# A change to a kernel

A Trainium2 kernel in raw Bass. Each change is traced through the code before it is run; then its result is given, and at the end why.

## The inputs

From the reference program:

~~~python
D_MODEL = 1024
BATCH = 1
SEQ = 512
DEPTH = 2
HEAD_DIM = 64
ATTN_W = D_MODEL // 2
N_Q_HEADS = ATTN_W // HEAD_DIM
N_KV_HEADS = N_Q_HEADS // 4
GQA_GROUP = N_Q_HEADS // N_KV_HEADS
KV_W = N_KV_HEADS * HEAD_DIM
CONV_W = D_MODEL // 4
CONV_HEADS = CONV_W // HEAD_DIM
CONV_K = 3
FFT_W = D_MODEL // 4
FFT_GROUP_DIM = 64
FFT_GROUPS = FFT_W // FFT_GROUP_DIM
MIX_W = ATTN_W + CONV_W + FFT_W
IN_SIZES = (ATTN_W, KV_W, KV_W, ATTN_W, CONV_W, CONV_W, CONV_W, CONV_W, FFT_W, FFT_W)
IN_W = sum(IN_SIZES)
GRID_W = 64
ROPE_THETA = 10000.0
ROPE_HALF = HEAD_DIM // 2
Q_BLOCK = 128
RMS_EPS = 1e-6
LN_EPS = 1e-5
DEEPNORM_ALPHA = (2 * DEPTH) ** 0.25
DEEPNORM_BETA = (8 * DEPTH) ** -0.25
ADA_SCALE = 0.1
N_EVEN = (DEPTH + 1) // 2
N_ODD = DEPTH // 2
D_FF = 2816
FFN_RES = 0.5
NORM_EPS = 1e-6
CHUNK = 64
CONV_W_2 = 4
GLA_HEADS = 4
GLA_DK = 64
GLA_DV = 128
GLA_LORA = 16
GLA_GATE_NORM = 16.0
GLA_QK = GLA_HEADS * GLA_DK
GLA_V = GLA_HEADS * GLA_DV
GDN_HEADS = 4
GDN_DK = 128
def setup_inputs(seed=0):
    out = dict(first_inputs(seed))
    for name, value in second_inputs(seed + 1).items():
        if name != "x":
            out[name + "_2"] = value
    return out
def setup_inputs(seed=0):
    import zlib
    import numpy as np
    out = dict(_drawn_inputs(seed))
    spreads = {}
    factors = {'b_ada': 4.133,
     'q_gain': 8.0,
     'k_gain': 8.0,
     'rwkv_a0_2': 3.509,
     'rwkv_k_k_2': 12.143,
     'rwkv_ln_w_2': 2.96,
     'rwkv_ln_b_2': 6.693,
     'lru_ba_2': 64.0,
     'lru_bx_2': 45.066,
     'lru_conv_b_2': 3.206}
    for name, (base, spread) in spreads.items():
        noise = np.random.default_rng([zlib.crc32(name.encode()), seed]).standard_normal(out[name].shape)
        drawn = base * np.exp(spread * noise) if base else spread * noise
        out[name] = __import__('jax').numpy.asarray(drawn.astype(out[name].dtype))
    for name, factor in factors.items():
        out[name] = (out[name] * factor).astype(out[name].dtype)
    return out
~~~

## The kernel

This version passes the check below. Parts that the changes do not touch are left out, as marked.

~~~python
from contextlib import ExitStack
import numpy as np
import concourse.bass as bass
from concourse import mybir
F32 = mybir.dt.float32
F32R = mybir.dt.float32r
ALU = mybir.AluOpType
ACT = mybir.ActivationFunctionType
AX_X = mybir.AxisListType.X
P = 128
D = 1024
T = 512
# ... lines 13 to 16 left out
CH = 64
NCH = T // CH
# ... lines 19 to 23 left out
RING_BANKS = 6
# ... lines 25 to 34 left out
GLR_ROW, DA_ROW, DB_ROW, EG_ROW, ED_ROW = 0, 32, 64, 0, 96
LX0, LY0, R0, RK0, RV0, WA0, GL0, N_ODD = 0, 4, 0, 4, 8, 12, 13, 22
U_LX, U_LY, U_WA, U_K, U_R, U_V, U_GL = 0, 4, 8, 9, 13, 17, 21
# ... lines 38 to 87 left out
    def signal(step=None):
# ... lines 89 to 98 left out
def write_program(nc, known, x_in, w_k, w_d0, w_d1, w_ada, vec_in, cst_in, small_in, dft_in, out):
    with ExitStack() as ctx:
# ... lines 101 to 116 left out
        GATE = sb("silu_gate", [P, 4, T])
        RSTD = sb("rstd", [P, 2, T])
        MOD = sb("modulation", [P, 2, 24])
        STAT = sb("softmax_stats", [P, 4, 32])
        LRUV = sb("lru_vectors", [P, 16])
        STATE = sb("state", [P, 4 * P])
        PS = [ctx.enter_context(nc.psum_tensor(f"bank{i}", [P, T], F32)) for i in range(8)]
# ... lines 124 to 128 left out
        tile_copied = sem("tile_copied")
# ... lines 130 to 133 left out
        pe_signal, pe_so_far, pe_done = step_counter("pe", sem("pe_steps"), known, seen)
        act_signal, act_so_far, act_done = step_counter("act", sem("act_steps"), known, seen)
        dve_signal, dve_so_far, dve_done = step_counter("dve", sem("dve_steps"), known, seen)
        def v(name, j=0):
            return VEC[:, VCOL[name] + j:VCOL[name] + j + 1]
# ... lines 139 to 141 left out
        def tile(i):
            return BIG[:, i, :]
        def by_tt(ap):
            return ap.rearrange("p (t c) -> p t c", t=TT)
        def by_chunk(ap):
            return ap.rearrange("p (n c) -> p n c", c=CH)
        def mask4(name):
            return cst(name).unsqueeze(1).broadcast_to([P, TT, P])
        def mask_chunks(name):
            return cst(name + "c").unsqueeze(1).broadcast_to([P, 4, CH])
        def col(tt, w=P):
            return slice(tt * w, tt * w + w)
        def loaded(u):
            return w_loaded[u % SLOTS], 16 * (u // SLOTS + 1)
        COUNT = {name: count for name, count, _ in STREAM}
        COPIED, n_copied = {}, 0
        for name, count, _ in STREAM:
# ... lines 159 to 161 left out
        def dense_bank(name, j):
            if name.startswith("firstout"):
                return PS[(1, 2, 3, 4, 5, 0)[j % 6]]
            if name == "mixout1":
                return PS[1 + j % 6]
# ... lines 167 to 173 stand in the diff
        def cumulated(j):
            return tile((12, 23)[j % 2])
        def probs(p, s):
            return GATE[:, s, :] if p % 2 else tile(22 + s)
        FFN_GROUPS = []
        for q, half in enumerate(HALVES):
# ... lines 180 to 183 left out
        def ffn_bank(*group):
            return PS[ffn_group(*group) % RING_BANKS]
# ... lines 186 to 195 left out
        INV = {"gdn": ([tile(i) for i in (17, 18, 19, 20)], [tile(i) for i in (41, 42, 43, 24)],
                       [tile(i) for i in (4, 5, 6, 7)], [tile(21), tile(12)], [tile(22), tile(23)])}
        KEYED = [tile(i) for i in (32, 33, 34, 35)]
# ... lines 199 to 205 stand in the diff
        def mask_heads(name):
            return cst(name + "c").unsqueeze(1).broadcast_to([P, 8, CH])
        def token_head(base, tt, r, j, s):
            return tile(base + j)[r:r + CH, tt * P + CH * s:tt * P + CH * s + CH]
# ... lines 210 to 213 left out
        def _(sp):
# ... lines 215 to 220 left out
            def load(u, kind, at):
                if u >= SLOTS:
                    sp.wait_ge(unit_split, u - SLOTS + 1)
                sp.dma_start(RING[:, u % SLOTS:u % SLOTS + 1, 0:WIDTH[kind]],
                             views[kind][:, at:at + 1, :]).then_inc(w_loaded[u % SLOTS], 16)
# ... lines 226 to 240 left out
        def _(pool):
            for l in range(DEPTH):
                pool.wait_ge(tile_copied, COPIED[f"first{l}"] + N_FIRST)
                pool.dma_start(BIG[:, 32:40, :], dft_in).then_inc(dft_in_s, 16)
        @block.tensor
        def _(pe):
            def mm(o, lhsT, rhs, start=True, stop=True):
                return pe.matmul(o, lhsT, rhs, start=start, stop=stop, skip_group_check=True)
            def step(ins, *name):
                ins.then_inc(*pe_signal(name if len(name) > 1 else name[0]))
# ... lines 251 to 292 left out
            def project(name):
                u0, c0 = UNIT0[name], COPIED[name]
                for j in range(LEAD):
                    if c0 + j >= RING_BANKS:
                        pe.wait_ge(tile_copied, c0 + j - RING_BANKS + 1)
                leading_units(u0, [dense_bank(name, j)[:] for j in range(LEAD)], name)
                for j in range(LEAD, COUNT[name]):
                    pe.wait_ge(unit_split, u0 + j + 1)
                    if c0 + j >= RING_BANKS:
                        pe.wait_ge(tile_copied, c0 + j - RING_BANKS + 1)
# ... lines 303 to 317 left out
            def token_major(name, t0, n, bank):
                for t in range(n):
                    pe.wait_ge(tile_copied, COPIED[name] + t0 + t + 1)
# ... lines 321 to 323 left out
            def first_block(l):
                name = f"first{l}"
                u0, c0 = UNIT0[name], COPIED[name]
                def part(j, a, b):
                    o, wh, wl = dense_bank(name, j)[:], WH[:, (u0 + j) % SPLIT, :], WL[:, (u0 + j) % SPLIT, :]
                    if a == 0:
                        pe.wait_ge(unit_split, u0 + j + 1)
                        if j >= FILLING + 2:
                            pe.wait_ge(tile_copied, c0 + j - 1)
                        elif FILLING > j >= 4:
                            pe.wait_ge(tile_copied, c0 + j - 3)
# ... lines 335 to 358 left out
                def fill(p, i):
                    at = 4 * p + i
# ... lines 361 to 375 left out
                def turn(p, s):
# ... lines 377 to 379 left out
                    else:
                        pe.wait_ge(tile_copied, c0 + FILLING)
# ... lines 382 to 393 left out
                def fourier_mix():
                    pe.wait_ge(consts_in, 64)
                    pe.wait_ge(tile_copied, c0 + FU0 + 1)
# ... lines 397 to 399 left out
                def fourier_features(tt):
                    if tt == 0:
                        pe.wait_ge(*act_done("fmix", l))
                    elif tt == 1:
                        pe.wait_ge(tile_copied, c0 + N_FIRST)
# ... lines 405 to 448 left out
                u0, c0 = UNIT0[name], COPIED[name]
# ... lines 450 to 464 left out
                for j in range(LEAD, KT):
                    pe.wait_ge(unit_split, u0 + j + 1)
                    if j >= 6:
                        pe.wait_ge(tile_copied, c0 + j - 5)
# ... lines 469 to 534 left out
            def linear_attention():
                m = "gla"
                pe.wait_ge(tile_copied, COPIED["mix0"] + N_EVEN)
# ... lines 538 to 576 left out
            def delta_rule():
# ... lines 578 to 621 left out
                for c in range(NCH):
                    r, tt = CH * (c % 2), c // 2
                    if c:
                        pe.wait_ge(*dve_done("dstate", c - 1))
                        for h in range(4):
                            ins = mm(PS[0][:, col(h)], INV[m][1][h][:, col(tt)], STATE[:, col(h)])
                        step(ins, "dws", c)
                        for h in range(4):
                            mm(PS[4 + h][:, col(c, CH)], STATE[:, col(h)], tile(13 + h)[:, col(c, CH)],
                               start=(c == 1), stop=False)
                    pe.wait_ge(*dve_done("dv", c))
                    if c < NCH - 1:
# ... lines 634 to 643 left out
            def odd_projection():
                name = "mix1"
                u0, c0 = UNIT0[name], COPIED[name]
                def part(j, a, b):
# ... lines 648 to 654 stand in the diff
                    if b == KT:
                        ins.then_inc(unit_used, 1)
                def lru_gates(j):
                    pe.wait_ge(*dve_done("lconv", j))
                    if j:
                        pe.wait_ge(*act_done("lgate", j - 1))
                    else:
                        pe.wait_ge(*act_done("sd", ("pre", name)))
                    mm(PS[6][:], SMALL[:, SCOL["lwa"] + j * P:SCOL["lwa"] + (j + 1) * P], tile(8 + j))
# ... lines 664 to 675 stand in the diff
                    step(ins, "kk2")
                def key_roots(j):
                    pe.wait_ge(*dve_done("krstd"))
                    if j >= 2:
                        pe.wait_ge(*dve_done("kk", j - 2))
                    step(mm(PS[6 + j % 2][:], cst("pick")[:, col(j)], tile(22)), "kroot", j)
# ... lines 682 to 702 stand in the diff
                    elif j == 18:
                        key_roots(2)
                        key_roots(3)
            def rwkv():
                def matrices(tt):
                    if tt:
                        pe.wait_ge(*dve_done("rmasked", tt - 1))
                    for bank, left in ((0, 28), (2, 4)):
                        for j in range(4):
                            for c in (2 * tt, 2 * tt + 1):
                                r = CH * (c % 2)
                                for s in range(2):
                                    f = slice(CH * s, CH * s + CH)
                                    ins = mm(PS[bank + s][r:r + CH, col(j)].rearrange("p (x c) -> p x c", x=2),
# ... lines 717 to 725 stand in the diff
                def each_matrix():
                    for j in range(4):
                        for s in range(2):
                            for r in (0, CH):
                                yield j, s, r, hc(2 * j + s)
                def key_values(tt):
                    pe.wait_ge(*act_done("rtok", tt, 0))
                    pe.wait_ge(*dve_done("raak", tt))
                    for j, s, r, h in each_matrix():
                        ins = mm(PS[4][r:r + CH, h], GATE[r:r + CH, tt, h], token_head(8, tt, r, j, s))
# ... lines 736 to 759 left out
                def solve(tt):
# ... lines 761 to 766 left out
                    if tt < 2:
                        pe.wait_ge(*act_done("rtok", 3, g))
# ... lines 769 to 780 left out
                def from_state(c):
# ... lines 782 to 785 left out
                    pe.wait_ge(*dve_done("rstate", c - 1))
# ... lines 787 to 821 left out
                def group_norm(tt, stage):
# ... lines 823 to 827 left out
                    elif stage == 1:
# ... lines 829 to 832 left out
                    elif stage == 2:
# ... lines 834 to 845 left out
                def leading(k):
# ... lines 847 to 853 left out
                    for j in range(LEAD):
                        ins = mm(dense_bank("mixout1", j)[:], WH[:, (u0 + j) % SPLIT, col(k)], H[:, KT + k, :],
# ... lines 856 to 867 stand in the diff
                    key_values(tt - 1)
                    tokens(tt)
# ... lines 870 to 891 left out
                for n in range(12):
# ... lines 893 to 895 left out
                    elif n % 3 == 1:
# ... lines 897 to 906 left out
                u0, c0 = UNIT0[name], COPIED[name]
                for j in range(LEAD, KT):
                    pe.wait_ge(unit_split, u0 + j + 1)
                    if j >= 6:
                        pe.wait_ge(tile_copied, c0 + j - 5)
                    elif j == 5:
# ... lines 913 to 938 left out
        def _(act):
            def a(o, i, func, *name, bias=0.0, scale=1.0, chain=True, accum=None):
                extra = {} if accum is None else {"accum_out": accum}
                ins = nc.scalar.activation(o, i, func, bias=bias, scale=scale, **extra)
                ins.then_inc(*act_signal((name if len(name) > 1 else name[0]) if name else None))
                if chain:
                    act.wait_ge(*act_so_far())
# ... lines 946 to 965 left out
            def project(name, dest=None, scale=None):
                u0, c0 = UNIT0[name], COPIED[name]
                for j in range(COUNT[name]):
                    if dest is not None:
# ... lines 970 to 972 left out
                        nc.scalar.activation(tile(dest + j), dense_bank(name, j)[:], ACT.Copy,
                                             scale=1.0 if scale is None else scale(j)).then_inc(tile_copied, 1)
# ... lines 975 to 991 left out
            def first_block(l):
                name = f"first{l}"
                u0, c0 = UNIT0[name], COPIED[name]
                def evict(j, func):
# ... lines 996 to 998 left out
                    nc.scalar.activation(tile(j), dense_bank(name, j)[:], func).then_inc(tile_copied, 1)
# ... lines 1000 to 1018 left out
                for p in range(PAIRS + 1):
# ... lines 1020 to 1029 left out
                    for s in range(2):
                        if p < PAIRS:
# ... lines 1032 to 1035 left out
                            a(probs(p, s), PS[2 * (p % 2) + s][:], ACT.Exp, "exp", l, p, s, bias=STAT[:, 1, w:w + 1],
                              scale=0.125, accum=STAT[:, 2, w:w + 1], chain=False)
# ... lines 1038 to 1082 left out
            def invert(m):
                lt, _, _, _, ps = INV[m[0]]
# ... lines 1085 to 1090 left out
            def linear_attention():
                act.wait_ge(tile_copied, COPIED["mix0"] + N_EVEN)
# ... lines 1093 to 1109 left out
            def delta_rule():
# ... lines 1111 to 1138 left out
                for h in range(4):
                    act.wait_ge(*pe_done("dtok", h))
                    for tt in range(TT):
                        c = tt * P + h
                        cols = tile(23)
                        a(tile(37 + h)[:, col(tt)], PS[h][:, col(tt)], ACT.Copy, scale=STAT[:, 1, 4 * tt + h:4 * tt + h + 1],
                          chain=False)
                        a(tile(29 + h)[:, col(tt)], PS[h][:, col(tt)], ACT.Copy,
                          scale=cols[:, c + ED_ROW:c + ED_ROW + 1], chain=False)
                    for tt in range(TT):
                        c = tt * P + h
                        last = dict(chain=False)
                        name = ("dtok", h) if tt == TT - 1 else ()
                        a(tile(8 + h)[:, col(tt)], PS[4 + h][:, col(tt)], ACT.Copy, *name,
                          scale=tile(23)[:, c + DB_ROW:c + DB_ROW + 1], **last)
# ... lines 1154 to 1161 left out
            def lru_lambda():
                a(LRUV[:, 0:4], v4("lam"), ACT.Abs)
                a(LRUV[:, 0:4], LRUV[:, 0:4], ACT.Exp, "lam", scale=-1.0, chain=False)
            def odd_projection():
                name = "mix1"
                u0, c0 = UNIT0[name], COPIED[name]
                def key_decays(j):
                    act.wait_ge(*dve_done("rcum", j))
                    a(tile(18 + j), cumulated(j), ACT.Exp, scale=DECAY, chain=False)
                    a(cumulated(j), cumulated(j), ACT.Exp, "rexp", j, scale=-DECAY, chain=False)
                def key_gain(j):
                    if j:
                        act.wait_ge(*dve_done("kgated", j - 1))
                    act.wait_ge(*act_done("rgate", j))
                    a(cst("sel"), tile(28 + j), ACT.Identity, "kgain", j, scale=v("ka", j), bias=ONE_LESS_KA[:, j:j + 1],
                      chain=False)
                for j in range(N_ODD):
                    if j > LEAD:
                        high(u0 + j + SPLIT)
                    act.wait_ge(tile_copied, c0 + j + 1)
                    if j < U_LY:
                        a(tile(8 + j), tile(LX0 + j), ACT.Identity, "lconv", j, scale=v("lconv", 12 + j),
                          bias=v("lconvb", j), chain=False)
                    elif j < U_WA:
                        a(GATE[:, j - U_LY, :], tile(LY0 + j - U_LY), ACT.Square, "gelu0", j - U_LY,
                          scale=float(np.sqrt(0.044715)), chain=False)
                    else:
                        if U_K <= j < U_R:
                            act.wait_ge(*dve_done("gelu", j - U_K))
                        elif j == U_R:
                            act.wait_ge(*dve_done("lmult0", 3))
                        elif j == U_V:
# ... lines 1194 to 1205 stand in the diff
                        for i in range(4):
# ... lines 1207 to 1234 stand in the diff
                    elif j >= 18:
                        if j == 18:
                            key_decays(1)
                        elif j >= 20:
# ... lines 1239 to 1242 left out
                for i in range(4):
                    act.wait_ge(*dve_done("ylru", i))
                    a(tile(Y_MIX[1][i]), GATE[:, i, :], ACT.Copy, "ylru", i, chain=False)
                act.wait_ge(*dve_done("shift", U_GL))
                a(tile(GL0), tile(GL0), ACT.Sigmoid, "gsig", chain=False)
            def rwkv():
                for tt in range(TT):
# ... lines 1250 to 1256 stand in the diff
                a(Z[3], PS[4][:], ACT.Copy, "rz", 3, chain=False)
                def output(tt):
                    act.wait_ge(*pe_done("ryc", 2 * tt + 1))
# ... lines 1260 to 1280 left out
                def deviation(tt):
                    act.wait_ge(*pe_done("gvar", tt))
                    a(tile(12)[:, P:2 * P], PS[0][:, 0:P], ACT.Sqrt, "gsd", tt, bias=v("epsg"), chain=False)
# ... lines 1284 to 1291 left out
                for k in range(4):
# ... lines 1293 to 1295 left out
                    elif k == 2:
# ... lines 1297 to 1342 left out
        def _(dve):
            ve = nc.vector
            def d(ins, *name, chain=True, pair=False):
                ins.then_inc(*dve_signal((name if len(name) > 1 else name[0]) if name else None))
                steps, value = dve_so_far()
                if pair:
                    dve.wait_ge(steps, value - 1)
                elif chain:
                    dve.wait_ge(steps, value)
            def stt(o, a, s, b, op0, op1):
                return ve.scalar_tensor_tensor(out=o, in0=a, scalar=s, in1=b, op0=op0, op1=op1)
# ... lines 1354 to 1436 left out
            def first_block(l):
                name = f"first{l}"
                u0, c0 = UNIT0[name], COPIED[name]
# ... lines 1440 to 1450 left out
                for j in range(FILLING):
                    low(u0 + j + SPLIT)
                    if K0 <= j < V0:
                        dve.wait_ge(tile_copied, c0 + j + 1)
# ... lines 1455 to 1470 left out
                def conv(j, part):
                    u, y, w = GATE[:, 3, :], tile(CU[j]), 6 * l + j
                    if part == 0:
                        dve.wait_ge(tile_copied, c0 + CB[j] + 1)
# ... lines 1475 to 1511 left out
            def residual(l):
                for k in range(KT):
                    dve.wait_ge(tile_copied, COPIED[f"firstout{l}"] + k + 1)
                    d(stt(X[:, k, :], X[:, k, :], ALPHA, tile(24 + k), ALU.mult, ALU.add), "res", l, k, chain=False)
                    low(UNIT0[f"firstout{l}"] + k + SPLIT)
            def project_scaled(name):
                u0, c0 = UNIT0[name], COPIED[name]
                for j in range(COUNT[name]):
                    dve.wait_ge(unit_used, u0 + j + 1)
                    ve.tensor_tensor(tile(j), dense_bank(name, j)[:], RSTD[:, 1, :], ALU.mult).then_inc(tile_copied, 1)
# ... lines 1522 to 1562 left out
            def invert(m):
                lt, xs, xts, nts, _ = INV[m[0]]
# ... lines 1565 to 1590 left out
            def linear_attention():
                dve.wait_ge(tile_copied, COPIED["mix0"] + N_EVEN)
# ... lines 1593 to 1604 left out
                for j in range(2):
                    dve.wait_ge(*pe_done("kv", j))
                    for c in range(NCH - 1):
                        kv = PS[4 + 2 * j + c // 4][:, col(c % 4)]
                        last = ("states",) if j == 1 and c == NCH - 2 else ()
# ... lines 1610 to 1620 left out
            def delta_rule():
# ... lines 1622 to 1668 left out
                for c in range(NCH):
# ... lines 1670 to 1675 left out
                    if c < NCH - 1:
                        dve.wait_ge(*pe_done("dupd", c))
                        if c == 0:
                            d(ve.tensor_copy(STATE[:], PS[1][:]), "dstate", c)
                        else:
                            for h in range(4):
                                d(stt(STATE[:, col(h)], STATE[:, col(h)], tile(33 + h)[:, c * CH + CH - 1:c * CH + CH],
                                      PS[1][:, col(h)], ALU.mult, ALU.add), *(("dstate", c) if h == 3 else ()),
                                  chain=(h == 3))
                head_norms("gdn", 4, Y_MIX[0][4:], v("gdnn"), DZ0)
            def lru_lambda():
                dve.wait_ge(*act_done("lam"))
                z, s, s2, acc = (LRUV[:, 4 * i:4 * i + 4] for i in range(4))
                d(ve.tensor_scalar(s, z, 2.0, None, ALU.add))
# ... lines 1690 to 1692 left out
                d(ve.tensor_scalar(acc, s2, 1 / 17, 1 / 15, ALU.mult, ALU.add))
                for n in (13, 11, 9, 7, 5, 3, 1):
                    d(ve.tensor_tensor(acc, acc, s2, ALU.mult))
                    d(ve.tensor_scalar(acc, acc, 1 / n, None, ALU.add))
                d(ve.tensor_tensor(acc, acc, s, ALU.mult))
                d(ve.tensor_scalar(z, v4("lam"), -1.0, 0.0, ALU.mult, ALU.max))
                d(stt(z, acc, 2.0, z, ALU.mult, ALU.add))
                d(ve.tensor_scalar(LRUV[:, 8:12], z, -8.0, None, ALU.mult))
                d(ve.tensor_scalar(LRUV[:, 12:16], z, 8.0, None, ALU.mult), "lam")
            def odd_projection():
                name = "mix1"
                u0, c0 = UNIT0[name], COPIED[name]
                mu = VEC[:, VCOL["mu"]:VCOL["mu"] + 14]
                d(ve.tensor_scalar(KEPT[:, 0:14], mu, -1.0, 1.0, ALU.mult, ALU.add), chain=False)
                d(ve.tensor_scalar(ONE_LESS_KA[:, 0:4], v4("ka"), -1.0, 1.0, ALU.mult, ALU.add))
                def lru_conv(j):
                    dve.wait_ge(*act_done("lconv", j))
                    for lag in range(1, 4):
                        x, y = tile(LX0 + j), tile(8 + j)
                        d(stt(y[:, lag:T], x[:, 0:T - lag], v("lconv", 4 * (3 - lag) + j), y[:, lag:T],
                              ALU.mult, ALU.add), *(("lconv", j) if lag == 3 else ()))
                def gelu_inner(j):
                    dve.wait_ge(*act_done("gelu0", j))
                    g = GATE[:, j, :]
                    d(stt(g, g, 1.0, tile(LY0 + j), ALU.add, ALU.mult), "gelu0", j, chain=False)
# ... lines 1718 to 1729 stand in the diff
                    d(ve.tensor_tensor(m, m, tile(14 + j), ALU.mult))
                    d(ve.tensor_tensor(m, m, tile(8 + j), ALU.mult))
                    d(ve.tensor_tensor_scan(tile(14 + j), tile(18 + j), m, 0.0, ALU.mult, ALU.add), "lscan", j, chain=False)
                def lru_out(j):
# ... lines 1734 to 1740 stand in the diff
                    d(stt(tile(t)[:, 1:T], raw(j)[:, 0:T - 1], v("mu", t), tile(t)[:, 1:T], ALU.mult, ALU.add),
                      "shift", j, chain=False)
                def cumulate(j):
                    dve.wait_ge(*act_done("rgate", j))
                    dve.wait_ge(*pe_done("rlora", 3))
                    dve.wait_ge(*pe_done("kk2"))
                    if j >= 2:
                        dve.wait_ge(*dve_done("rkb", j - 2))
                    d(ve.tensor_tensor_scan(cumulated(j), cst("reset"), tile(18 + j), 0.0, ALU.mult, ALU.add), "rcum", j,
                      chain=False)
                def unit_keys(j):
                    dve.wait_ge(*pe_done("kroot", j))
                    d(stt(tile(24 + j), tile(RK0 + j), v("kk", j), PS[6 + j % 2][:], ALU.mult, ALU.mult), "kk", j, chain=False)
                def decayed(j):
                    k, r, kk, b = tile(RK0 + j), tile(R0 + j), tile(24 + j), tile(28 + j)
# ... lines 1756 to 1760 left out
                    d(stt(tile(14 + j), r, v("rk", j), k, ALU.mult, ALU.mult), "bonus0", j, chain=False)
                    dve.wait_ge(*act_done("rexp", j))
                    d(ve.tensor_copy(STAT[:, 2, 8 * j:8 * j + 8], by_chunk(e)[:, :, CH - 1]), chain=False)
                    kc, ec = by_chunk(kk), by_chunk(e)
                    d(stt(kc[:, :, 1:CH], kc[:, :, 1:CH], -1.0, ec[:, :, 0:CH - 1], ALU.mult, ALU.mult), chain=False)
# ... lines 1766 to 1768 left out
                    d(ve.tensor_tensor(k, k, inverse, ALU.mult), "rkb", j, chain=False)
                for j in range(N_ODD):
                    dve.wait_ge(unit_used, u0 + j + 1)
                    if j < U_WA:
                        o = tile(j)
                    else:
                        o = raw(j)
                        if j >= U_WA + 2:
                            dve.wait_ge(*dve_done("shift", j - 2))
# ... lines 1778 to 1801 stand in the diff
                    elif j == 18:
                        unit_keys(0)
                        unit_keys(1)
                        decayed(0)
                    elif j == 19:
                        cumulate(2)
                        unit_keys(2)
                        unit_keys(3)
                        decayed(1)
                    elif j >= 20:
# ... lines 1812 to 1830 stand in the diff
                    def masked(o, bank, x, name, *step):
                        x4 = PS[bank].rearrange("p (j x c) -> p j x c", j=4, x=2)[:, :, x, :]
                        d(ve.tensor_tensor(o, x4, mask_chunks(name), ALU.mult), *step, chain=False)
                    for s in range(2):
# ... lines 1835 to 1840 stand in the diff
                        masked(BIG[:, 4:8, at], 2 + s, 0, "incl", *(("rmasked", tt) if s else ()))
                def level_mask(tt, b):
# ... lines 1843 to 1845 left out
                def start_inverse(tt):
# ... lines 1847 to 1851 left out
                    d(ve.tensor_tensor(by_head(XT[g]), by_head(NT[g]), mask_heads("ident"), ALU.add), "xt", tt, 0,
                      chain=False)
                def first_level(tt):
# ... lines 1855 to 1858 left out
                    d(ve.tensor_tensor(by_head(XS[g]), by_head(PS[2 * g][:]), mask_heads("ident"), ALU.add), "xs", tt, 0,
# ... lines 1860 to 1864 left out
                def update(tt, b):
                    g = tt % 2
                    if b < LEVELS - 1:
                        dve.wait_ge(*pe_done("xs", tt, b))
                        dve.wait_ge(*dve_done("xs", tt, b - 1))
                        d(ve.tensor_tensor(XS[g], XS[g], PS[2 * g][:], ALU.add), "xs", tt, b, chain=False)
                    dve.wait_ge(*pe_done("xt", tt, b))
                    dve.wait_ge(*dve_done("xt", tt, b - 1))
                    d(ve.tensor_tensor(XT[g], XT[g], PS[2 * g + 1][:], ALU.add), "xt", tt, b, chain=False)
                def add_state(c):
# ... lines 1875 to 1879 left out
                    for s in range(2):
                        z = Z[tt][r, 256 * s:256 * s + 256]
                        d(ve.tensor_tensor(z, z, PS[4 + s][r, 0:256], ALU.add), *(("ruc", c) if s else ()), chain=False)
                def new_state(c):
# ... lines 1884 to 1893 stand in the diff
                                           decay.broadcast_to([P, 4, CH]), ALU.mult))
                for half in range(2):
# ... lines 1896 to 1915 left out
                def group_norm(tt, stage):
# ... lines 1917 to 1920 left out
                    elif stage == 1:
                        dve.wait_ge(*act_done("gsd", tt))
                        d(ve.reciprocal(tile(12)[:, 0:P], tile(12)[:, P:2 * P]), "grstd", tt, chain=False)
                    elif stage == 2:
                        dve.wait_ge(*pe_done("gpick", tt))
                        dve.wait_ge(*dve_done("gcentred", tt))
                        for j in range(4):
                            x = tile(j)[:, col(tt)]
                            d(stt(x, x, v("lnw", j), PS[0][:, col(j)], ALU.mult, ALU.mult),
                              *(("gscaled", tt) if j == 3 else ()), chain=(j == 3))
                        for j in range(4):
                            x = tile(j)[:, col(tt)]
                            d(stt(x, x, v("lnbb", j), tile(14 + j)[:, col(tt)], ALU.add, ALU.add), chain=(j == 3))
# ... lines 1934 to 1976 left out
            for i in range(DEPTH):
# ... lines 1978 to 1989 left out
                for k in range(KT):
                    dve.wait_ge(tile_copied, COPIED[f"mixout{i}"] + k + 1)
# ... lines 1992 to 2005 left out
def _weights(a):
# ... lines 2007 to 2015 left out
    def ffn(i, j):
        at = 0
# ... lines 2018 to 2086 left out
def _constants():
# ... lines 2088 to 2138 left out
    scale = 1.0 / np.sqrt(T * 64.0)
# ... lines 2140 to 2142 left out
def kernel(**inputs):
# ... lines 2144 to 2163 left out
    _, known = program({})
    nc, _ = program(known)
# ... lines 2166 to 2168 left out
~~~

## The check

Each version is built for the chip and then run in the instruction-level simulator with its race detector on. The run must end, and the outputs must be finite and agree with the reference within bounds. A version can fail by a data race, a semaphore race, a deadlock, NaN or inf, wrong values, a read of memory that it has not written, or a refusal by the build. The simulator fills memory that was never written with NaN and refuses most reads of bytes that still belong to an earlier tile.

## Change 1, to the kernel above

~~~diff
--- before.py
+++ after.py
@@ -167,7 +167,7 @@
             if name.startswith("first"):
                 return PS[2 + j % 4] if j < FILLING else PS[6 + j % 2]
             if name == "mix1":
-                return PS[j % RING_BANKS]
+                return PS[j if j < RING_BANKS else (j - RING_BANKS) % 4]
             return PS[(COPIED[name] + j) % RING_BANKS]
         def raw(j):
             return (cst("cos"), cst("sin"))[j % 2]
@@ -199,7 +199,7 @@
         Z = [tile(40), tile(41), cst("sin"), cst("sel")]
         XS, XT = [tile(12), tile(22)], [tile(23), cst("cos")]
         NT, NXS = [GATE[:, 0, :], GATE[:, 1, :]], [GATE[:, 2, :], GATE[:, 3, :]]
-        TOKENS = (8, 36, 18, 24)
+        TOKENS = ((8, 8), (28, 36), (4, 18), (24, 24))
         KEPT, ONE_LESS_KA = MOD[:, 0, :], MOD[:, 1, :]
         def by_head(ap):
             return ap.rearrange("p (h c) -> p h c", c=CH)
@@ -648,7 +648,9 @@
                     o, wh, wl = dense_bank(name, j)[:], WH[:, (u0 + j) % SPLIT, :], WL[:, (u0 + j) % SPLIT, :]
                     if a == 0:
                         pe.wait_ge(unit_split, u0 + j + 1)
-                        if j >= RING_BANKS:
+                        if j >= RING_BANKS + 4:
+                            pe.wait_ge(tile_copied, c0 + j - 3)
+                        elif j >= RING_BANKS:
                             pe.wait_ge(tile_copied, c0 + j - RING_BANKS + 1)
                     for k in range(a, b):
                         ins = product(o, wh[:, col(k)], wl[:, col(k)], H[:, k, :], H[:, KT + k, :], k == 0, k == KT - 1)
@@ -664,12 +666,15 @@
                     step(mm(PS[7][:], SMALL[:, SCOL["lwx"] + j * P:SCOL["lwx"] + (j + 1) * P], tile(8 + j)), "lgate", j)
                 def low_rank(j):
                     pe.wait_ge(*act_done("wtanh"))
-                    pe.wait_ge(*(act_done("rgate", j - 1) if j else act_done("lgate", 3)))
+                    if j:
+                        pe.wait_ge(*act_done("rgate", j - 1))
+                    else:
+                        pe.wait_ge(tile_copied, c0 + RING_BANKS)
                     wa2 = SMALL[:, SCOL["wa2"]:SCOL["wa2"] + 4 * P]
-                    mm(PS[6][:], wa2[0:64, col(j)], tile(WA0)[0:64, :])
-                    step(mm(PS[7][:], wa2[64:128, col(j)], tile(WA0)[64:128, :]), "rlora", j)
+                    mm(PS[4][:], wa2[0:64, col(j)], tile(WA0)[0:64, :])
+                    step(mm(PS[5][:], wa2[64:128, col(j)], tile(WA0)[64:128, :]), "rlora", j)
                 def key_squares():
-                    pe.wait_ge(*act_done("rgate", 3))
+                    pe.wait_ge(*act_done("lgate", 3))
                     for j in range(4):
                         pe.wait_ge(*act_done("kksq", j))
                         ins = mm(PS[6][32 * j:32 * j + 32, :], cst("blk1")[:, 32:96:2], tile(22 + j))
@@ -682,21 +687,21 @@
                 leading_units(u0, [dense_bank(name, j)[:] for j in range(LEAD)], name)
                 for j in range(LEAD, N_ODD):
                     part(j, 0, 4)
-                    if j == 14:
+                    if 7 <= j <= 10:
+                        lru_gates(j - 7)
+                    elif j == 16:
                         low_rank(1)
-                    elif j == 15:
+                    elif j == 17:
                         low_rank(3)
                     part(j, 4, KT)
                     if j == LEAD:
                         rms_of(("pre", name), tile(0), dve_done("sum", name))
-                    if 3 < j <= 7:
-                        lru_gates(j - 4)
-                    elif j == 13:
+                    if j == 14:
+                        key_squares()
+                    elif j == 15:
                         low_rank(0)
-                    elif j == 14:
+                    elif j == 16:
                         low_rank(2)
-                    elif j == 15:
-                        key_squares()
                     elif j == 17:
                         key_roots(0)
                         key_roots(1)
@@ -717,9 +722,11 @@
                                              tile(left + j)[f, col(c, CH)], BIG[f, j:j + 25:24, col(c, CH)])
                         step(ins, "rmat", tt, left)
                 def tokens(tt):
-                    for q, base in enumerate(TOKENS):
+                    for q, (base, _) in enumerate(TOKENS):
                         if tt:
                             pe.wait_ge(*(act_done("rtok", tt - 1, q) if q else act_done("rz", tt - 1)))
+                        else:
+                            pe.wait_ge(*dve_done("bonus", q))
                         for j in range(4):
                             ins = pe.transpose(PS[4 + q][:, col(j)], tile(base + j)[:, col(tt)], cst("ident"))
                         step(ins, "rtok", tt, q)
@@ -856,12 +863,11 @@
                                  start=False, stop=(k == KT - 1))
                         if k == KT - 1:
                             ins.then_inc(unit_used, 1)
-                pe.wait_ge(*dve_done("rkb", 3))
-                matrices(0)
                 for j in range(4):
                     pe.wait_ge(*dve_done("bonus0", j))
                     step(mm(PS[4 + j][:], cst("blk1"), tile(14 + j)), "bonus", j)
-                pe.wait_ge(*dve_done("rprep"))
+                pe.wait_ge(*dve_done("rkb", 3))
+                matrices(0)
                 tokens(0)
                 for tt in range(1, TT):
                     matrices(tt)
@@ -1194,12 +1200,18 @@
                             act.wait_ge(*dve_done("lscan", 3))
                         a(tile(SHIFTED[j]), raw(j), ACT.Copy, "kept", j, scale=KEPT[:, SHIFTED[j]:SHIFTED[j] + 1],
                           chain=False)
-                    if 5 <= j <= 8:
-                        i = j - 5
+                    if 7 <= j <= 10:
+                        i = j - 7
                         act.wait_ge(*pe_done("lgate", i))
                         a(tile(i), PS[6][:], ACT.Sigmoid, bias=v("lba", i), chain=False)
-                        a(tile(14 + i), PS[7][:], ACT.Sigmoid, "lgate", i, bias=v("lbx", i), chain=(j == 8))
+                        a(tile(14 + i), PS[7][:], ACT.Sigmoid, "lgate", i, bias=v("lbx", i), chain=(j == 10))
                     if j == 8:
+                        for i in range(4):
+                            act.wait_ge(*dve_done("gelu0", i))
+                            a(GATE[:, i, :], GATE[:, i, :], ACT.Sigmoid, "gelu", i, scale=float(np.sqrt(8 / np.pi)), chain=False)
+                    if j == 10:
+                        act.wait_ge(*dve_done("shift", U_WA))
+                        a(tile(WA0)[0:64], tile(WA0)[0:64], ACT.Tanh, "wtanh", chain=False)
                         act.wait_ge(*dve_done("lam"))
                         for i in range(4):
                             a(tile(18 + i), tile(i), ACT.Exp, "la", i, scale=LRUV[:, 8 + i:9 + i], chain=False)
@@ -1207,28 +1219,26 @@
                             act.wait_ge(*act_done("la", i))
                             a(tile(i), tile(i), ACT.Tanh, "ltanh", i, scale=LRUV[:, 12 + i:13 + i], chain=False)
                             a(tile(26 + i), tile(18 + i), ACT.Square, "lsq", i, chain=False)
-                        for i in range(4):
-                            act.wait_ge(*dve_done("gelu0", i))
-                            a(GATE[:, i, :], GATE[:, i, :], ACT.Tanh, "gelu", i, scale=float(np.sqrt(2 / np.pi)), chain=False)
-                    if j == 9:
-                        act.wait_ge(*dve_done("shift", U_WA))
-                        a(tile(WA0)[0:64], tile(WA0)[0:64], ACT.Tanh, "wtanh", chain=False)
+                    if j == 12:
                         for i in range(4):
                             act.wait_ge(*dve_done("lmult0", i))
+                            a(tile(26 + i), tile(26 + i), ACT.Relu, "lrelu", i, chain=False)
+                        for i in range(4):
+                            act.wait_ge(*act_done("lrelu", i))
                             a(tile(26 + i), tile(26 + i), ACT.Sqrt, "lmult", i, chain=False)
-                    if 10 <= j <= 13:
-                        i = j - 10
+                    if 11 <= j <= 14:
+                        i = j - 11
                         act.wait_ge(*dve_done("shift", U_K + i))
                         a(tile(22 + i), tile(RK0 + i), ACT.Square, "kksq", i, scale=v("kk", i), chain=False)
-                    if j in (13, 14):
-                        act.wait_ge(*dve_done("lscan", 3))
-                        for i in (2 * j - 26, 2 * j - 25):
-                            act.wait_ge(*pe_done("rlora", i))
-                            a(tile(18 + i), PS[6][:], ACT.Sigmoid, bias=v("w0", i), chain=False)
-                            a(tile(28 + i), PS[7][:], ACT.Sigmoid, "rgate", i, bias=v("a0", i), chain=False)
-                    if j == 15:
+                    if j == 14:
                         act.wait_ge(*pe_done("kk2"))
                         a(tile(22), PS[6][:], ACT.Sqrt, "kksd", bias=v("eps6"), chain=False)
+                    if j in (15, 16):
+                        act.wait_ge(*dve_done("lscan", 3))
+                        for i in (2 * j - 30, 2 * j - 29):
+                            act.wait_ge(*pe_done("rlora", i))
+                            a(tile(18 + i), PS[4][:], ACT.Sigmoid, bias=v("w0", i), chain=False)
+                            a(tile(28 + i), PS[5][:], ACT.Sigmoid, "rgate", i, bias=v("a0", i), chain=False)
                     if j == 17:
                         key_decays(0)
                         key_gain(0)
@@ -1250,7 +1260,7 @@
                     if tt:
                         act.wait_ge(*pe_done("rz", tt - 1))
                         a(Z[tt - 1], PS[4][:], ACT.Copy, "rz", tt - 1, chain=False)
-                    for q, base in enumerate(TOKENS):
+                    for q, (_, base) in enumerate(TOKENS):
                         act.wait_ge(*pe_done("rtok", tt, q))
                         a(BIG[:, base:base + 4, col(tt)], by_tt(PS[4 + q][:]), ACT.Copy, "rtok", tt, q, chain=False)
                 act.wait_ge(*pe_done("rz", 3))
@@ -1718,12 +1728,11 @@
                 def gelu_outer(j):
                     dve.wait_ge(*act_done("gelu", j))
                     g = GATE[:, j, :]
-                    d(stt(g, g, 1.0, tile(LY0 + j), ALU.add, ALU.mult), "gelu", j, chain=False)
+                    d(ve.tensor_tensor(g, g, tile(LY0 + j), ALU.mult), "gelu", j, chain=False)
                 def lru_root(j):
                     dve.wait_ge(*act_done("lsq", j))
                     m = tile(26 + j)
-                    d(stt(m, m, 1.0, tile(j), ALU.add, ALU.mult))
-                    d(ve.tensor_scalar(m, m, 0.0, None, ALU.max), "lmult0", j, chain=False)
+                    d(stt(m, m, 1.0, tile(j), ALU.add, ALU.mult), "lmult0", j, chain=False)
                 def lru_scan(j):
                     dve.wait_ge(*act_done("lmult", j))
                     m = tile(26 + j)
@@ -1734,7 +1743,7 @@
                     dve.wait_ge(*dve_done("lscan", j))
                     dve.wait_ge(*dve_done("gelu", j))
                     g = GATE[:, j, :]
-                    d(stt(g, tile(14 + j), 0.5, g, ALU.mult, ALU.mult), "ylru", j, chain=False)
+                    d(ve.tensor_tensor(g, tile(14 + j), g, ALU.mult), "ylru", j, chain=False)
                 def shift(j):
                     dve.wait_ge(*act_done("kept", j))
                     t = SHIFTED[j]
@@ -1778,24 +1787,29 @@
                     ve.tensor_tensor(o, dense_bank(name, j)[:], RSTD[:, 1, :], ALU.mult).then_inc(tile_copied, 1)
                     if j > LEAD:
                         low(u0 + j + SPLIT)
-                    if 1 <= j <= 4:
-                        lru_conv(j - 1)
-                    if 5 <= j <= 8:
-                        gelu_inner(j - 5)
+                    if 4 <= j <= 7:
+                        lru_conv(j - 4)
+                    if j in (7, 8):
+                        gelu_inner(2 * j - 14)
+                        gelu_inner(2 * j - 13)
                     if j > U_WA:
                         shift(j - 1)
                     if j == 9:
                         for i in range(4):
                             gelu_outer(i)
+                    if j == 11:
+                        for i in range(4):
                             lru_root(i)
-                    if 10 <= j <= 13:
-                        lru_scan(j - 10)
-                    if j in (14, 15):
-                        lru_out(2 * j - 28)
-                        lru_out(2 * j - 27)
-                    if j == 16:
+                    if j in (13, 14):
+                        lru_scan(2 * j - 26)
+                        lru_scan(2 * j - 25)
+                    if j == 15:
                         dve.wait_ge(*act_done("kksd"))
                         d(ve.reciprocal(tile(22), tile(22)), "krstd", chain=False)
+                    if j in (15, 16):
+                        lru_out(2 * j - 30)
+                        lru_out(2 * j - 29)
+                    if j == 16:
                         cumulate(0)
                     elif j == 17:
                         cumulate(1)
@@ -1812,19 +1826,11 @@
                         if j == 20:
                             cumulate(3)
                         decayed(j - 18)
-                last = STAT[:, 2, :].rearrange("p (j c) -> p j c", c=NCH)
                 for j in range(4):
-                    dve.wait_ge(*dve_done("rkb", j))
                     dve.wait_ge(*pe_done("bonus", j))
-                    d(ve.tensor_tensor(tile(14 + j), PS[4 + j][:], tile(RV0 + j), ALU.mult), chain=False)
-                for j in range(4):
-                    at = last[:, j, :].unsqueeze(2).broadcast_to([P, NCH, CH])
-                    d(ve.tensor_tensor(by_chunk(tile(36 + j)), by_chunk(tile(28 + j)), at, ALU.mult), chain=False)
-                    d(ve.tensor_tensor(by_chunk(tile(18 + j)), by_chunk(tile(RK0 + j)), at, ALU.mult),
-                      *(("rprep",) if j == 3 else ()), chain=False)
+                    d(ve.tensor_tensor(tile(14 + j), PS[4 + j][:], tile(RV0 + j), ALU.mult), "bonus", j, chain=False)
                 shift(U_GL)
                 dve.wait_ge(*act_done("ylru", 3))
-                dve.wait_ge(*dve_done("rprep"))
             def rwkv():
                 for tt in range(TT):
                     dve.wait_ge(*pe_done("rmat", tt, 4))
@@ -1835,6 +1841,7 @@
                         masked(by_head(GATE[:, tt, 256 * s:256 * s + 256]), 2 + s, 1, "strict", *(("raak", tt) if s else ()))
                     for s in range(2):
                         masked(by_head(KEYED[tt][:, 256 * s:256 * s + 256]), s, 1, "strict")
+                    dve.wait_ge(*pe_done("rtok", tt, 2))
                     for s in range(2):
                         at = slice(tt * P + CH * s, tt * P + CH * s + CH)
                         masked(BIG[:, 28:32, at], s, 0, "incl")
@@ -1884,10 +1891,14 @@
                     if c == NCH - 1:
                         return
                     dve.wait_ge(*pe_done("rupd", c))
-                    if c == 0:
-                        d(ve.tensor_copy(STATE[:, 0:256], PS[6][:, 0:256]), "rstate", c)
-                    else:
-                        d(ve.tensor_tensor(STATE[:, 0:256], STATE[:, 256:512], PS[6][:, 0:256], ALU.add), "rstate", c)
+                    for j in range(4):
+                        o, last = STATE[:, col(j, CH)], STAT[:, 2, 8 * j + c:8 * j + c + 1]
+                        named = ("rstate", c) if j == 3 else ()
+                        if c == 0:
+                            d(ve.tensor_scalar(o, PS[6][:, col(j, CH)], last, None, ALU.mult), *named, chain=(j == 3))
+                        else:
+                            d(stt(o, PS[6][:, col(j, CH)], last, STATE[:, 256 + j * CH:256 + j * CH + CH], ALU.mult, ALU.add),
+                              *named, chain=(j == 3))
                     if c < NCH - 2:
                         decay = STAT[:, 2, :].rearrange("p (j c) -> p j c", c=NCH)[:, :, c + 1:c + 2]
                         d(ve.tensor_tensor(by_head(STATE[:, 256:512]), by_head(STATE[:, 0:256]),
~~~

### Trace

1. Hunks in order.
 - `dense_bank("mix1")`: units 0..5 on banks 0..5, then units 6..21 on banks 0..3.
 - `TOKENS` becomes (source, destination) pairs; q=1 reads tiles 28..31 and writes 36..39, q=2 reads 4..7 and writes 18..21.
 - `part`: new ring wait for j >= 10.
 - `low_rank` moves to banks 4/5 with a new first wait; `key_squares` waits `lgate 3`.
 - PE schedule: gates inside parts 7..10, key squares after 14, low rank after or inside 15..17.
 - `tokens(0)` waits DVE `bonus q`; the bonus matmuls go before `matrices(0)`.
 - Act: gates at 7..10, gelu as Sigmoid at 8, decays at 10, Relu/Sqrt at 12, `kksq` at 11..14, `kksd` at 14, `rgate` at 15/16.
 - DVE: matching moves; `rprep` removed; `bonus` named; a `rtok` wait before the masks; `new_state` scales by `last`.

2. Ring. Unit 6 takes bank 0 and waits `c0 + 1`, so unit 0 is copied. Unit 9 takes bank 3 after count 4. Unit 10 takes bank 0, previous user unit 6; `c0 + j - 3` = c0+7 means units 0..6 are copied. Unit 21 takes bank 3, previous user 17, count 18. All match. Units 18..21 end on banks 0..3, and `matrices(0)` waits `rkb 3`, which DVE reaches in `decayed(3)` at j=21 after the last copy.

3. Banks 4 and 5. `low_rank(0)` waits `c0 + RING_BANKS`, so units 4 and 5 have been copied; later ones wait `rgate j-1`, signalled after the bank 5 read, which follows the bank 4 read. Could the bonus matmul write bank 4 before `rgate 3` reads it? `bonus0 0` is issued at DVE j=18, after `shift(17)`, which waits Act `kept 17`. That step lies behind `rgate 3` (Act j=16) on the same counter, so the bank is free.

4. Banks 6 and 7. Gates j>0 wait `lgate j-1`. `key_squares` waits `lgate 3`, and its four row groups of bank 6 are read by `kksd` after `kk2`. `key_roots` waits `krstd`, which follows `kksd`. For bonus 2 and 3, `bonus0 2` is on DVE j=20, after `unit_keys(2)` and `(3)` at 19. Closed.

5. Deadlock, first trips. PE gate 0 in part 7 needs `lconv 0`, made at DVE j=4 from Act j=0. Act j=7 needs copy 7, hence part 7, then reads the gate. PE part 8 needs `lgate 0`; Act j=8 reads gate 1, then waits `gelu0` 0..3, made on DVE at 7 and 8 from Squares at Act 4..7. DVE j=9 copies after part 9, whose gate 2 needs `lgate 1` from Act 8. Act 9 `kept` waits `gelu 0`, which DVE 9 gives from Act 8's sigmoids. No cycle.

6. Deadlock, middle. DVE 11 `lru_root` needs `lsq` from Act 10; Act 12 needs `lmult0` from DVE 11; DVE 13 needs `lmult` from Act 12. `key_squares` after part 14 needs `kksq 3` of Act 14, which needs copy 14 (part 14 done) and `shift(12)` from DVE 13. Act 14 then waits `kk2`, with nothing further required.

7. Deadlock, tail. Act 15 needs `rlora 0` (after part 15) and `rlora 1` (inside part 16, after `rgate 0`). Act 16 needs `rlora 2` and `rlora 3`; the last is inside part 17 and waits `rgate 2`. DVE j=16 `cumulate(0)` waits `rlora 3`; does PE 17 need a later DVE step? Its first part needs count c0+14, and Act 16 needs only copy 16, which precedes `cumulate(0)`. The units come from `low`/`high` calls SPLIT ahead, made before these waits. It advances.

8. Tile reuse in the projection. `lgate` overwrites LX tile i only after the PE gate, hence after `lconv i`. Keys overwrite LY tiles 4..7 after `gelu`; R waits `lmult0 3`; V waits `lscan 3`. `rgate` overwrites tiles 18.. and 28.. after `lscan 3`, so the LRU buffers in 26..29 are finished. `cumulated(0)` is tile 12, WA0, guarded by `rlora 3`; `cumulated(1)` is tile 23, guarded by `kk2`. The chain at Act j=10 covers all four sigmoids before `la`.

9. Arithmetic. 0.5·y·(1+tanh(z)) = y·sigmoid(2z), and 2·sqrt(2/π) = sqrt(8/π); the 0.5 is dropped from `lru_out`. Relu replaces the max with 0, with `lrelu i` waited before the root. Consistent.

10. The removed `rprep`. Previously b and k were multiplied by `last` before transposition; now `new_state` multiplies. Partition is the key channel, block j is 64 columns, and `STAT[:, 2, 8 * j + c]` is chunk c's end decay of tile j. It gives last_c·PS, plus the stored last_c·state for c>0, since the other half was made with index c+1 on the previous trip. That equals the former update. Each `stt` has one PSUM tensor, one SBUF tensor and a [P,1] scalar. The three unchained slices are disjoint, and the j=3 signal with its wait covers all four on the in-order engine.

11. Tokens against masks. Could the mask overwrite tiles 28..31 or 4..7 before transposition? `dve.wait_ge(*pe_done("rtok", tt, 2))` precedes both writes and covers q=1 and q=2; `rmat` covers the matrix reads. `matrices(tt+1)` waits `rmasked tt`, and PE `tokens(tt)` waits only Act work and, through `key_values(tt-1)`, the earlier `raak`. No loop. Destinations 36..39 and 18..21 are written after `rkb 3`, when `decayed` has finished.

12. Tokens against bonus. `tokens(0)` q=0 waits only `bonus 0`; Act then rewrites tiles 8..11, columns 0..127, in place. DVE bonus 1..3 still read tiles 9..11 in full: is this a race? Before `rwkv`, Act executes `act.wait_ge(*dve_done("shift", U_GL))`. That shift now follows the whole bonus loop, so its counter value includes `bonus 3`. Closed. Each bank 4+q has its own `bonus q` wait before the transpose. ScalarE and VectorE queues are strict FIFO by the Trainium skill's PSUM page, which supports these in-order counters.

13. Forecast: no open fault in the printed lines. The riskiest access is Act's in-place token write over V while DVE bonus reads it, closed by the `shift, U_GL` wait; next is the mask over untransposed b and k, closed by the `rtok tt, 2` wait. The unseen body of `decayed` and SPLIT leave some doubt. A pass is expected.

Verdict before the run: it passes the check (chance of passing: 85 in 100).

### Result

The version passed the check. It also gave the right result on a Trainium2 chip.

## Why change 1 passed

A near version deadlocked:

~~~text
DeadlockException: Deadlock detected!
simulate(): machine quiescent with 39 timeline(s) still parked — deadlock:
  core 0 I-10795: parked on SemWait { wait: SyncWait { sync_type: semaphore, id: 115, ant_name: Some("act_steps"), wait_mode: sem_ge_imm, wait_value: Some(694), wait_reg: None }, receive_overhead_ns: 29 }
  core 0 I-17608: parked on SemWait { wait: SyncWait { sync_type: semaphore, id: 106, ant_name: Some("unit_used"), wait_mode: sem_ge_imm, wait_value: Some(335), wait_reg: None }, receive_overhead_ns: 8 }
~~~

From that version to this one:

~~~diff
--- before.py
+++ after.py
@@ -688,6 +688,6 @@
                 for j in range(LEAD, N_ODD):
                     part(j, 0, 4)
-                    if j == 9:
-                        lru_gates(3)
+                    if 7 <= j <= 10:
+                        lru_gates(j - 7)
                     elif j == 16:
                         low_rank(1)
@@ -697,7 +697,5 @@
                     if j == LEAD:
                         rms_of(("pre", name), tile(0), dve_done("sum", name))
-                    if 6 <= j <= 8:
-                        lru_gates(j - 6)
-                    elif j == 14:
+                    if j == 14:
                         key_squares()
                     elif j == 15:
@@ -1203,9 +1201,9 @@
                         a(tile(SHIFTED[j]), raw(j), ACT.Copy, "kept", j, scale=KEPT[:, SHIFTED[j]:SHIFTED[j] + 1],
                           chain=False)
-                    if 7 <= j <= 9:
-                        for i in ((0,), (1,), (2, 3))[j - 7]:
-                            act.wait_ge(*pe_done("lgate", i))
-                            a(tile(i), PS[6][:], ACT.Sigmoid, bias=v("lba", i), chain=False)
-                            a(tile(14 + i), PS[7][:], ACT.Sigmoid, "lgate", i, bias=v("lbx", i), chain=(j == 9))
+                    if 7 <= j <= 10:
+                        i = j - 7
+                        act.wait_ge(*pe_done("lgate", i))
+                        a(tile(i), PS[6][:], ACT.Sigmoid, bias=v("lba", i), chain=False)
+                        a(tile(14 + i), PS[7][:], ACT.Sigmoid, "lgate", i, bias=v("lbx", i), chain=(j == 10))
                     if j == 8:
                         for i in range(4):
~~~

The easiest break is the gate chain on banks 6 and 7. `lru_gates(j)` waits `act_done("lgate", j - 1)` on PE. Act reads that gate only after `act.wait_ge(tile_copied, c0 + j + 1)` for its own trip, and that copy waits on DVE for `unit_used`, which PE raises after the unit's second half.

Here `if 7 <= j <= 10:` puts gate j-7 in the middle of part j, and Act reads it in trip j. Gate 3 stands in part 10 and waits `lgate 2`. Act gives that in trip 9, which needs only parts up to 9, and those are finished. The link therefore points one part back.

The near version kept `lru_gates(3)` in part 9, and Act read gates 2 and 3 both in trip 9. PE, halfway through part 9, waited for `lgate 2`. Act trip 9 and DVE both waited for unit 9, and unit 9 needed the rest of part 9.

The message shows waits on `act_steps` and `unit_used`. These are likely PE's `lgate 2` wait and a wait for unit 9; the message names neither. The rule, that a wait inside part j may need only Act trips before j, comes from the code.

The trace in hindsight. The forecast was right. Step 5 decided it for the gates, but it followed only gates 0 to 2. It left out gate 3, whose `lgate 2` comes from Act trip 9, the very link that closed the cycle in the near version.

Step 7, "Act 16 needs only copy 16", is false: that trip also waits `lscan 3`, given at DVE 14, and `rlora` 2 and 3.

Step 11, "PE `tokens(tt)` waits only Act work", is false for tt = 0, which waits DVE `bonus q`; that loop stands before DVE's `rwkv`.

Step 7 on `low`/`high` and SPLIT leans on left-out lines. The pass settles the doubt for the simulator; the chip run gave the right result too.

To carry over. When matmuls with a cross-engine wait are moved into the middle of a projection part, check that the awaited Act step lies in a trip whose copy needs only earlier parts, and check the last gate as well as the first.
